# A change to a kernel

A Trainium2 kernel in raw Bass. Each change is traced through the code before it is run; then its result is given, and at the end why.

## The inputs

From the reference program:

~~~python
D_MODEL = 1024
BATCH = 1
SEQ = 256
DEPTH = 1
DEC_BATCH = 1
DEC_SEQ = 64
PAST_LEN = 512
CHUNK = 64
N_META = 16
Q_BLOCK = 128
M_HEADS = 4
M_DK = D_MODEL // M_HEADS
M_DV = D_MODEL // M_HEADS
M_QK = M_HEADS * M_DK
M_V = M_HEADS * M_DV
CONV_W = 4
A_HEADS = 8
NOPE_DIM = 128
ROPE_DIM = 64
V_HEAD = 128
Q_LORA = 3 * D_MODEL // 8
KV_LORA = D_MODEL // 4
ROPE_THETA = 10000.0
ATTN_SCALE = (NOPE_DIM + ROPE_DIM) ** -0.5
N_EXPERTS = 32
TOP_K = 4
D_FF = D_MODEL
SWIGLU_LIMIT = 7.0
SWIGLU_ALPHA = 1.702
MOE_BLOCK = 128
EPS = 1e-6
IN_SIZES = (2 * M_QK, M_V, M_V, M_HEADS, M_HEADS, Q_LORA, KV_LORA, ROPE_DIM, D_MODEL, D_MODEL)
IN_SPLITS = tuple(int(s) for s in np.cumsum(IN_SIZES)[:-1])
D_IN = int(sum(IN_SIZES))
kernel_name = 'hybrid_mlstm_mla_moe_stream_step'
~~~

The reference program's inputs, by name, type and shape:

~~~text
x_prompt: float32 [1, 256, 1024]
x_sample: float32 [1, 64, 1024]
cache_kv_latent: float32 [1, 1, 512, 256]
cache_k_rope: float32 [1, 1, 512, 64]
state_mlstm_C: float32 [1, 1, 4, 256, 256]
state_mlstm_n: float32 [1, 1, 4, 256]
state_mlstm_m: float32 [1, 1, 4]
state_conv: float32 [1, 1, 3, 2048]
meta_tokens: float32 [16, 1024]
g_mix_norm: float32 [1, 1024]
w_in: float32 [1, 1024, 6856]
b_if: float32 [1, 8]
w_conv: float32 [1, 4, 2048]
b_conv: float32 [1, 2048]
g_mh_norm: float32 [1, 1024]
w_proj_a: float32 [1, 1024, 1024]
g_q_norm: float32 [1, 384]
g_kv_norm: float32 [1, 256]
w_uq: float32 [1, 384, 1536]
w_uk: float32 [1, 256, 8, 128]
w_uv: float32 [1, 256, 8, 128]
w_proj_b: float32 [1, 1024, 1024]
w_out: float32 [1, 1024, 1024]
g_ffn_norm: float32 [1, 1024]
w_router: float32 [1, 1024, 32]
b_router: float32 [1, 32]
w_gate_up: float32 [1, 32, 1024, 2048]
b_gate_up: float32 [1, 32, 2048]
w_down: float32 [1, 32, 1024, 1024]
b_down: float32 [1, 32, 1024]
g_final_norm: float32 [1024]
~~~

## The kernel

This version passes the check below. Parts that the changes do not touch are left out, as marked.

~~~python
import concourse.bass as bass
import numpy as np
from concourse import mybir
from contextlib import ExitStack
F32 = mybir.dt.float32
I32 = mybir.dt.int32
U32 = mybir.dt.uint32
ALU = mybir.AluOpType
ACT = mybir.ActivationFunctionType
AX = mybir.AxisListType
D = 1024
KD = D // 128
TS, TM, TX = 64, 16, 256
TP = TM + TX
NT = TS + TP
# ... lines 16 to 20 left out
NOPE, ROPE, KVL, QL = 128, 64, 256, 384
NE, TOPK, BLK = 32, 4, 64
MAXB = NE + NT * TOPK // BLK
NB1 = MAXB + 2
# ... lines 25 to 35 stand in the diff
CONST_N = _at
def constants():
    c = np.zeros((128, CONST_N), np.float32)
    def put(name, a):
        o, n = CONST_AT[name]
        c[:a.shape[0], o:o + n] = a
    put("ident", np.eye(128))
    put("ones", np.ones((128, 128)))
    put("below", np.triu(np.ones((128, 128)), 1))
    half = ROPE // 2
    pos = np.concatenate([TM + PAST + np.arange(TS), np.arange(TP)]).astype(np.float32)
    freq = np.float32(10000.0) ** (-np.arange(half, dtype=np.float32) / np.float32(half))
    ang = (pos[None, :] * freq[:, None].astype(np.float32)).astype(np.float32)
    put("cos", np.concatenate([np.cos(ang), np.cos(ang)]))
    put("sin", np.concatenate([-np.sin(ang), np.sin(ang)]))
    put("swap", np.roll(np.eye(ROPE), half, axis=0))
    mask = np.zeros((64, NT))
    for c0, n in CHUNKS:
        mask[:, c0:c0 + n] = np.where(np.arange(64)[:, None] <= np.arange(n)[None, :], 0.0, NEG)
    put("mask", mask)
    sel = np.zeros((4, 4, 128))
    for h in range(4):
        sel[h, h] = 1
    put("sel", sel.reshape(4, 512))
# ... lines 60 to 66 stand in the diff
    put("tok", first + p - NT)
    put("tok4", TOPK * (first + p - NT) + np.tile(np.arange(TOPK), 3)[None, :])
    put("pad", np.concatenate([NT + p % BLK, 2 * (TOPK * NT + p % BLK) + p // BLK,
                               np.where(p % BLK, 2 * NT, NT - 1)], axis=1))
    return c
PANELS = [("ifq", 0), ("kv", 1), ("uq0", 2), ("ukuv", 3), ("qk0", 0), ("qk1", 1), ("qk2", 0), ("uq1", 2), ("qk3", 1),
# ... lines 73 to 88 left out
        return ("o", 4 * c + s)
    n = 2 * (c - 2) + s // 2
    return ("yb", n) if s % 2 else ("g", 8 + n)
# ... lines 92 to 99 stand in the diff
        for h in (0, 1):
            j += [("qn", hp, h), ("qr", hp, h)]
        j += [mla_fill(hp, "q")] + [("qrs", hp, h) for h in (0, 1)] + [("ql", hp, i) for i in range(4)]
# ... lines 103 to 131 left out
    j += [("pos",), ("cntT",), ("x2T", 2, 0), ("x2T", 2, 1), ("lg", 2), ("pend",), ("tab",), ("be",), ("gT",), ("tab2",)]
# ... lines 133 to 139 left out
def build(nc, i, o, x_rows_dram, y_rows_dram):
    with ExitStack() as ctx:
        def sb(name, shape, dt=F32):
            return ctx.enter_context(nc.sbuf_tensor(name, shape, dt))
        def sem(name):
            return ctx.enter_context(nc.semaphore(name))
        ring = sb("ring", [128, 6 * SLOT])
        r_xt = sb("r_xt", [128, KD * NT])
        r_o = sb("r_o", [128, KD * NT])
        r_kv = sb("r_kv", [128, 3968])
        r_qk = sb("r_qk", [128, 16 * (NT + 3)])
        r_v = sb("r_v", [128, KD * NT])
        r_c = sb("r_c", [128, 4112])
        const = sb("const", [128, CONST_N])
        bgu = sb("bgu", [128, 512])
        vec_rows = sb("vec_rows", [128, 128])
        conv_rows = sb("conv_rows", [48, 128])
        vec = sb("vec", [128, 112])
        convst = sb("convst", [128, 3, 16])
        b_router_b = sb("b_router_b", [128, NE])
        u_pad = sb("u_pad", [128, 2, NT + 6])
        sig = sb("sig", [128, 2, NT + 3])
# ... lines 162 to 168 stand in the diff
        hs = sb("hs", [64, 8, 4])
        nrow = sb("nrow", [8, 2, 128])
        st = sb("st", [128, 2, 8])
        wrow = sb("wrow", [4, 2, NT])
        def cst(name, rows=128):
            at, n = CONST_AT[name]
            return const[0:rows, at:at + n]
        def r3(ap, a):
            return ap.rearrange("p (a b) -> p a b", a=a)
        ident = cst("ident")
# ... lines 179 to 182 left out
        xT = r3(r_xt[:, :], KD)
        qk = r3(r_qk[:, :], 16)
        vT = r3(r_v[:, :], KD)
        oT = r3(ring[:, 3 * SLOT:3 * SLOT + KD * NT], KD)
        cq = r3(r_kv[:, 0:1008], 3)
        lat = r3(r_kv[:, 1008:1680], 2)
        krT = r_kv[0:64, 1680:2016]
        kvrow = r3(r_kv[:, 2016:3296], 4)
# ... lines 191 to 196 stand in the diff
        R_IG, R_LF, R_B, R_A, R_DN, R_WK = (rows4[:, n, :] for n in range(6))
        R_MX, R_WI = wrow[:, 0, :], wrow[:, 1, :]
        krow = r3(scratch[0:64, 0:2048], 2)
# ... lines 200 to 219 left out
        ovT = r3(r_o[:, :], KD)
        mixed = r3(r_kv[:, 0:KD * NT], KD)
        x1 = r3(r_c[:, 0:3072], 3)
        x2 = r3(r_qk[:, 0:3072], 3)
        x2T = r3(r_o[:, :], KD)
        g_ffn_b = r_v[:, 1216:2240]
        g_fin_b = r_xt[:, 0:1024]
        w_rt = r3(r_xt[:, 1024:1280], KD)
        tab_at = [3072]
        def small(n, rows=128):
            a = tab_at[0]
            tab_at[0] += n
            assert tab_at[0] <= 16 * (NT + 3)
            return r_qk[0:rows, a:a + n]
        logit = r3(small(3 * NE), 3)
        top = r3(small(24), 3)
        topi = r3(small(24), 3)
        topif = r3(small(24), 3)
        onehot = small(12 * NE).rearrange("p (t k e) -> p t k e", t=3, k=4)
        chosen = r3(small(3 * NE), 3)
        gate = r3(small(24), 3)
        gsum = small(8)
        posm = r3(small(3 * NE), 3)
        slotc, blkc, valc = small(12), small(12), small(12)
        nblkT, pendT = small(1, NE), small(1, NE)
        cmpT = small(NB1, NE)
        idxf = r3(small(2 * NB1), 2)
        idx = r3(small(2 * NB1), 2)
        now = small(2)
        val4 = small(12)
        gmat = r3(small(3 * NE), 3)
        dest = r3(small(12), 3)
        nblk = small(NE)
        pend = small(NE)
        start = small(NE)
        be = small(NB1)
# ... lines 256 to 262 stand in the diff
        prod = r_o[:, 0:384].rearrange("p (t k e) -> p t k e", t=3, k=4)
        cmp6 = r_v[:, 2240:2240 + NE * 6].rearrange("p (e n) -> p e n", n=6)
        xg = r3(r_kv[:, 0:512], 8)
        hidT = r3(r_kv[:, 512:1024], 4)
        gt = r_kv[:, 1024:1536]
        up = r_kv[:, 2048:2560]
        sg = r_o[:, 0:512]
        gateT = r_o[0:NE, 2048:2048 + NT]
        hid = r_v[:, 0:512]
        xrow = r_v[0:BLK, 1216:2240]
# ... lines 273 to 281 left out
        banks = [ctx.enter_context(nc.psum_tensor(f"bank{b}", [128, 512], F32)) for b in range(8)]
        bank_full = [sem(f"bank_full{b}") for b in range(8)]
        bank_free = [sem(f"bank_free{b}") for b in range(8)]
        def bank(name):
            return banks[JOB[name] % 8]
        def filled(eng, *name):
            n = JOB[name]
            eng.wait_ge(bank_full[n % 8], n // 8 + 1)
        def taken(eng, *name):
            n = JOB[name]
            eng.wait_ge(bank_free[n % 8], n // 8 + 1)
        ld_const, ld_vec, ld_mem, ld_late, ld_ident, ld_bgu = map(sem, (
            "ld_const", "ld_vec", "ld_mem", "ld_late", "ld_ident", "ld_bgu"))
        ld_x = [sem(f"ld_rows{t}") for t in range(3)]
        ld_cache, ld_x1, ld_C, stored_kv = sem("ld_cache"), sem("ld_x1"), sem("ld_C"), sem("stored_kv")
        slot_in = [sem(f"slot_in{n}") for n in range(4)]
        up_in = [sem(f"up_in{n}") for n in range(8)]
        dn_in = [sem(f"dn_in{n}") for n in range(4)]
        (rms_v, rms_s, xn_ready, cq_ready, kv_ready, kr_ready, low_v, low_s, conv_done, sig_ready, qk_ready,
         tail_done, pad_set, ones_set, n_set, lg_d, lg_a, gates_x, gates4, wprev_ready, e_ready, q_scaled, hs_v, hs_s,
         hn_ready, q_ready, pmax, pnorm, mix_a, x1_ss, x1_v, x1_s, x2_ready, chosen_set, gate_x, gate_e, moe_tab,
         stored, stored_c) = map(sem, (
             "rms_v", "rms_s", "xn_ready", "cq_ready", "kv_ready", "kr_ready", "low_v", "low_s", "conv_done",
# ... lines 305 to 311 stand in the diff
             "m_dve", "m_pick", "m_turn", "m_hidT", "fin_v", "fin_ss", "fin_s", "fin_out", "all_out"))
        m_rows_in, m_read = sem("m_rows_in"), sem("m_read")
        x_sent, yrow_free = sem("x_sent"), sem("yrow_free")
        nblkT_set, cmpT_set, gates_norm, inblk_set, tab_d, tab_p, idx_set, table_clear, be_set, idx_now = map(sem, (
            "nblkT_set", "cmpT_set", "gates_norm", "inblk_set", "tab_d", "tab_p", "idx_set", "table_clear", "be_set",
            "idx_now"))
        bd_full, bd_free, pool_goes = sem("bd_full"), sem("bd_free"), sem("pool_goes")
        fin_y = [sem(f"fin_y{n}") for n in range(6)]
        dve_step, act_step = sem("dve_step"), sem("act_step")
# ... lines 321 to 325 left out
        in_at = {"ifq": (4096, 392), "kv": (4488, 320)}
# ... lines 327 to 332 left out
        PV, loads, need = {}, {}, {}
        slot_sum = [0] * 4
        for name, p in PANELS:
            if name in in_at:
                at, n = in_at[name]
                PV[name] = r3(pslot(p, 8 * n), 8)
                loads[name] = [(PV[name], w_in[:, :, at:at + n])]
            elif name[:2] in sq_w:
                PV[name] = r3(pslot(p, 4096), 8)
                c = int(name[2])
                loads[name] = [(PV[name], sq_w[name[:2]][:, :, 512 * c:512 * c + 512])]
            elif name[:2] == "uq":
                PV[name] = r3(pslot(p, 3 * 768), 3)
                c = int(name[2])
                loads[name] = [(PV[name], i["w_uq"][0].rearrange("(k p) c -> p k c", p=128)[
                    :, :, 768 * c:768 * c + 768])]
            else:
                v = pslot(p, 4096)
                PV["uk"], PV["uv"] = r3(v[:, 0:2048], 2), r3(v[:, 2048:4096], 2)
                loads[name] = [(PV[w], i["w_" + w][0].rearrange("(k p) h n -> p k (h n)", p=128))
# ... lines 353 to 355 left out
        def panel_here(eng, name):
            eng.wait_ge(slot_in[dict(PANELS)[name]], need[name])
        gu = i["w_gate_up"][0].rearrange("e (k p) f -> p e k f", p=128)
        dn = i["w_down"][0].rearrange("e (h j p) f -> p e h j f", p=128, h=2)
        block = ctx.enter_context(nc.Block())
        @block.sync
        def _(sp):
# ... lines 363 to 369 left out
                slot = dict(PANELS)[name]
                for dst, src in loads[name]:
                    sp.dma_start(dst, src).then_inc(slot_in[slot], 16)
# ... lines 373 to 380 stand in the diff
                         ).then_inc(ld_cache, 16)
            sp.dma_start(cache_row[:, :, 256:320], i["cache_k_rope"][0, 0].rearrange("(t p) r -> p t r", p=128)
                         ).then_inc(ld_cache, 16)
            panel("uq0")
            panel("ukuv")
            sp.dma_start(b_router_b[:, :], i["b_router"].broadcast_to([128, NE])).then_inc(ld_mem, 16)
            filled(sp, "cq", 2)
            panel("qk0")
# ... lines 389 to 395 stand in the diff
            filled(sp, "qr", 1, 1)
            panel("uq1")
            filled(sp, "qk", 7)
# ... lines 399 to 431 left out
            sp.dma_start(g_ffn_b, i["g_ffn_norm"].broadcast_to([128, D])).then_inc(ld_late, 16)
# ... lines 433 to 452 left out
            with sp.Fori(1, NE) as e:
                before = sp.value_load(firsti[0:1, bass.ds(e, 1)].bitcast(I32), min_val=0, max_val=MAXB)
                for k in range(8):
                    sp.wait_ge(m_up, before * 8 + k + 1)
# ... lines 457 to 479 left out
        @block.tensor
        def _(pe):
            def begin(*name):
                n = JOB[name]
                if n >= 8:
                    pe.wait_ge(bank_free[n % 8], n // 8)
                return banks[n % 8]
            def end(ins, *name):
                ins.then_inc(bank_full[JOB[name] % 8], 1)
# ... lines 489 to 496 left out
            b = begin("vecT")
            end(turn(b[:, 0:NVEC], vec_rows[0:NVEC, :]), "vecT")
            b = begin("convT")
            end(turn(b[:, 0:48], conv_rows[:, :]), "convT")
            for t, (c0, n) in enumerate(ROWS):
                pe.wait_ge(xn_ready, t + 1)
                for s in range(2):
                    b = begin("xT", t, s)
                    for k in range(4):
                        ins = turn(b[:, n * k:n * k + n], xn_rows[0:n, t, 128 * (4 * s + k):128 * (4 * s + k) + 128])
                    end(ins, "xT", t, s)
            def project(name, panel, at, m, src=xT, kk=KD):
                b = begin(*name)
                end(group(b[0:m, 0:NT], [(PV[panel][:, k, at:at + m], src[:, k, :]) for k in range(kk)]), *name)
            for t in range(3):
# ... lines 512 to 525 stand in the diff
                turn(b[:, 0:128], cache_row[:, t, 0:128])
                turn(b[:, 128:256], cache_row[:, t, 128:256])
                end(turn(b[0:64, 256:384], cache_row[:, t, 256:320]), "cacheT", t)
            pe.wait_ge(ld_const, 16)
            for name, lo, hi in (("ssq", 0, 3), ("ssk", 3, 5)):
# ... lines 531 to 537 stand in the diff
                if name is None:
                    return
                kind, n = name
                panel = {"qk": f"qk{n // 4}", "v": f"v{n // 4}", "o": f"o{n // 4}", "g": f"g{n // 4}",
                         "ya": f"pa{n // 4}", "yb": f"pb{n // 4}"}[kind]
                panel_here(pe, panel)
                project(name, panel, 128 * (n % 4), 128, {"ya": oT, "yb": ovT}.get(kind, xT))
# ... lines 545 to 547 left out
            for t, (c0, m) in enumerate(KEYS):
                b = begin("kvrow", t)
                turn(b[0:m, 0:128], lat[:, 0, c0:c0 + m])
                turn(b[0:m, 128:256], lat[:, 1, c0:c0 + m])
                end(turn(b[0:m, 256:320], krT[:, c0:c0 + m]), "kvrow", t)
            pe.wait_ge(gates4, 1)
            b = begin("cols")
            for c, (c0, m) in enumerate(CHUNKS):
                for q, row in enumerate((R_A, R_DN, R_WK)):
                    at = 12 * c + 4 * q
                    ins = turn(b[0:m, at:at + 4], row[:, c0:c0 + m])
            end(ins, "cols")
            for t in range(4):
                taken(pe, "cacheT", t)
                taken(pe, "kvrow", t)
            panel_here(pe, "ukuv")
            for hp in range(4):
                b = begin("ukT", hp)
                for h in (0, 1):
                    for r in (0, 1):
                        at = 128 * (2 * hp + h)
                        ins = turn(b[:, 256 * h + 128 * r:256 * h + 128 * r + 128], PV["uk"][:, r, at:at + 128])
                end(ins, "ukT", hp)
                w = f"uq{hp // 2}"
                panel_here(pe, w)
                for h in (0, 1):
                    at = 192 * (2 * (hp % 2) + h)
                    project(("qn", hp, h), w, at, 128, cq, 3)
                    project(("qr", hp, h), w, at + 128, 64, cq, 3)
                fill(mla_fill(hp, "q"))
                for h in (0, 1):
                    taken(pe, "qr", hp, h)
                    b = begin("qrs", hp, h)
                    end(group(b[0:64, 0:NT], [(cst("swap", 64), qx[:, h, :])]), "qrs", hp, h)
                taken(pe, "ukT", hp)
# ... lines 583 to 754 left out
            def count(t):
                n = ROWS[t][1]
                pe.wait_ge(chosen_set, t + 1)
                pe.matmul(pos[:, NE * t:NE * t + NE], cst("below")[0:n, :], chosen[0:n, t, :], start=(t == 0), stop=True,
                          skip_group_check=True)
                ins = pe.matmul(pos[:, NE * (t + 1):4 * NE].rearrange("p (a e) -> p a e", e=NE), cst("ones")[0:n, :],
                                chosen[0:n, t:t + 1, :].broadcast_to([n, 3 - t, NE]), start=(t == 0), stop=(t == 2),
                                skip_group_check=True)
# ... lines 763 to 765 left out
                if t == 2:
                    end(ins, "cntT")
# ... lines 768 to 773 left out
            b = begin("pend")
            end(group(b[0:NE, 0:1], [(cst("below")[0:NE, 0:NE], nblkT[:, :])]), "pend")
# ... lines 776 to 779 left out
            b = begin("tab")
            end(group(b[0:BLK, 0:2 * NB1], pairs), "tab")
            pe.wait_ge(cmpT_set, 1)
            b = begin("be")
            end(group(b[:, 0:NB1], [(cst("ones")[0:NE, :], cmpT[:, :])]), "be")
            pe.wait_ge(gates_set, 1)
            b = begin("gT")
            for t, (c0, m) in enumerate(ROWS):
                ins = turn(b[0:NE, c0:c0 + m], gmat[0:m, t, :])
            end(ins, "gT")
            b = begin("tab2")
            end(group(b[BLK:2 * BLK, 0:2 * NB1], pairs), "tab2")
            taken(pe, "gT")
# ... lines 793 to 795 left out
            for s in range(2):
                b = begin("bd", 0, s)
                end(down_bias(b, 0, s), "bd", 0, s)
            xt_bank, ht_bank, gate_bank, up_bank, out_bank = (banks[n] for n in range(5))
            def tokens_turned():
                for k in range(8):
                    ins = turn(xt_bank[:, BLK * k:BLK * k + BLK], xrow[:, 128 * k:128 * k + 128])
                ins.then_inc(m_gath, 1)
            pe.wait_ge(moe_tab, 1)
            for name in ("pos", "cntT", "pend", "be", "tab", "gT", "tab2"):
                taken(pe, name)
            for s in range(2):
                taken(pe, "bd", 0, s)
            nb = pe.value_load(nbi[0:1, 0:1].bitcast(I32), min_val=NE, max_val=MAXB)
            pe.wait_ge(m_xrow, 16)
# ... lines 811 to 820 stand in the diff
                w = up_w(k)
                if k < 7:
                    for q in range(4):
                        ins = pe.matmul(half(gate_bank if q < 2 else up_bank, q % 2), xg[:, k, :],
                                        w[:, 512 * q:512 * q + 512], start=False, stop=False, skip_group_check=True)
                    ins.then_inc(m_up, 1)
                    return
                for bank_, q0, done in ((gate_bank, 0, m_gate), (up_bank, 2, m_up)):
                    for t in range(2):
                        ins = pe.matmul(half(bank_, t), xg[:, 7, :], w[:, 512 * (q0 + t):512 * (q0 + t) + 512],
                                        start=False, stop=True, skip_group_check=True)
                    ins.then_inc(done, 1)
            def hidden_turned(b):
                pe.wait_ge(m_hid, b + 1)
                for j in range(4):
                    ins = turn(ht_bank[:, 128 * j:128 * j + 128], hid[:, 128 * j:128 * j + 128])
                ins.then_inc(m_turn, 1)
            def down(j, e):
                pe.wait_ge(dn_in[j], 16 * e + 16)
                w = dn_w(j)
                for h in range(2):
                    for t in range(2):
                        ins = pe.matmul(half(out_bank, t), hidT[:, j, BLK * h:BLK * h + BLK],
                                        w[:, h, 512 * t:512 * t + 512], start=(j == 0 and h == 0),
# ... lines 845 to 851 stand in the diff
            for n, (t, s) in enumerate([(t, s) for t in (1, 2) for s in range(2)]):
                down_bias(banks[4 + n], t, s).then_inc(bd_full, 1)
            pe.wait_ge(bd_free, 1)
            last = pe.snap(nb - 1)
            with pe.Fori(0, last) as b:
                e = pe.value_load(bei[0:1, bass.ds(b, 1)].bitcast(I32), min_val=0, max_val=NE - 1)
                e1 = pe.value_load(bei[0:1, bass.ds(pe.snap(b + 1), 1)].bitcast(I32), min_val=0, max_val=NE - 1)
# ... lines 859 to 867 stand in the diff
                down(0, e)
                down(1, e)
                gate_up(0, e1)
                down(2, e)
                gate_up(1, e1)
                down(3, e)
                for k in range(2, 8):
                    gate_up(k, e1)
            pe.wait_ge(m_xrow, 16 * nb + 16)
            pe.sem_inc(m_rows_in, 1)
            tokens_turned()
            hidden_turned(last)
# ... lines 880 to 883 left out
        @block.scalar
        def _(act):
            steps = [0]
            def step(ins):
                steps[0] += 1
                ins.then_inc(act_step, 1)
                act.wait_ge(act_step, steps[0])
            def take(ins, *name):
                n = JOB[name]
                ins.then_inc(bank_free[n % 8], 1)
                act.wait_ge(bank_free[n % 8], n // 8 + 1)
            def signal(ins, s, v):
                ins.then_inc(s, 1)
                act.wait_ge(s, v)
            def copy(out, src, scale=1.0):
                return act.activation(out, src, ACT.Copy, scale=scale)
# ... lines 900 to 913 left out
                act.wait_ge(rms_v, t + 1)
                signal(act.activation(ss[0:n, t:t + 1], ss[0:n, t:t + 1], ACT.Sqrt), rms_s, 4 + t)
            filled(act, "vecT")
# ... lines 917 to 922 stand in the diff
            signal(act.activation(R_MX, R_MX, ACT.Ln), lg_a, 2)
            for n in range(3):
                filled(act, "cq", n)
                signal(act.activation(sq[:, n, :], bank(("cq", n))[:, 0:NT], ACT.Square), cq_ready, n + 1)
                take(copy(cq[:, n, :], bank(("cq", n))[:, 0:NT], vec[:, V_GQ + n:V_GQ + n + 1]), "cq", n)
            act.wait_ge(gates_x, 1)
            step(act.activation(R_WI, R_WI, ACT.Exp, scale=-1.0))
            step(act.activation(R_DN, R_DN, ACT.Exp, scale=-1.0))
            signal(act.activation(R_WK, R_WK, ACT.Exp), gates4, 1)
            for n in range(2):
# ... lines 933 to 940 stand in the diff
                step(copy(cache_lat[:, :, 128 * t:128 * t + 128], p[:, 0:256].rearrange("p (r t) -> p r t", r=2)))
                take(copy(cache_kr[:, 128 * t:128 * t + 128], p[0:64, 256:384]), "cacheT", t)
            for n, r in enumerate((rq, rk)):
                act.wait_ge(low_v, n + 1)
                signal(act.activation(r, r, ACT.Sqrt), low_s, n + 1)
            def sigmoid_qk(n):
# ... lines 947 to 949 left out
                signal(act.activation(sig[:, n % 2, :], qk[:, n, :], ACT.Sigmoid), sig_ready, n + 1)
            act.wait_ge(pad_set, 1)
            def fill(name):
# ... lines 953 to 956 left out
                if kind == "qk":
# ... lines 958 to 962 left out
                    step(copy(u_pad[:, n % 2, 0:3], convst[:, :, n]))
                    step(copy(u_pad[:, n % 2, 3:67], p[:, 0:64]))
                    take(copy(u_pad[:, n % 2, 70:342], p[:, 64:NT]), *name)
                elif kind == "v":
# ... lines 967 to 969 left out
                    take(copy(vT[:, n, :], p[:, 0:NT]), *name)
                elif kind == "o":
                    filled(act, *name)
                    take(act.activation(oT[:, n, :], p[:, 0:NT], ACT.Sigmoid), *name)
                elif kind == "g":
# ... lines 975 to 978 left out
                    take(act.activation(sig[:, n % 2, 0:NT], p[:, 0:NT], ACT.Sigmoid), *name)
            fill(("qk", 0))
            for t, (c0, m) in enumerate(KEYS):
                filled(act, "kvrow", t)
                take(copy(kvrow[0:m, t, :], bank(("kvrow", t))[0:m, 0:320]), "kvrow", t)
# ... lines 984 to 1036 left out
            for c, (c0, m) in enumerate(CHUNKS):
                if c:
                    taken(act, "s", c - 1)
                for h in range(4):
                    signal(act.activation(wexp[0:m, h, 0:m], emat[0:m, h, c0:c0 + m], ACT.Exp,
                                          bias=colT[0:m, c, 0, h:h + 1]), e_ready, 4 * c + h + 1)
# ... lines 1043 to 1058 left out
                for h in range(4):
# ... lines 1060 to 1062 left out
                    take(copy(num[0:m, c % 2, h, :], p[0:m, 0:257]), "num", c, h)
# ... lines 1064 to 1068 left out
                if c in (0, 5):
                    filled(act, "nT", c)
                    take(copy(nrow[:, c // 5, :], bank(("nT", c))[0:8, 0:128]), "nT", c)
            for n in range(8):
                fill(("g", n))
            def norm_x1(t):
                n = ROWS[t][1]
                taken(act, "out", t, 0)
                taken(act, "out", t, 1)
# ... lines 1078 to 1081 left out
            def x2_turned(t):
                c0, m = ROWS[t]
                for s in range(2):
                    filled(act, "x2T", t, s)
                    take(copy(x2T[:, 4 * s:4 * s + 4, c0:c0 + m],
# ... lines 1087 to 1095 left out
            take(copy(gateT, bank(("gT",))[0:NE, 0:NT]), "gT")
            act.wait_ge(moe_tab, 1)
            nb = act.value_load(nbi[0:1, 0:1].bitcast(I32), min_val=NE, max_val=MAXB)
            def tokens():
                return copy(xg[:, :, :], banks[0][:, :].rearrange("p (k s) -> p k s", k=8))
# ... lines 1101 to 1108 stand in the diff
                copy(hidT[:, :, :], banks[1][:, :].rearrange("p (j s) -> p j s", j=4)).then_inc(m_hidT, 1)
                act.wait_ge(m_down, 4 * b + 4)
                copy(yrow, banks[4][:, :]).then_inc(m_yrow, 1)
# ... lines 1112 to 1120 left out
        @block.vector
        def _(dve):
            steps = [0]
            def step(ins):
                steps[0] += 1
                ins.then_inc(dve_step, 1)
                dve.wait_ge(dve_step, steps[0])
            def take(ins, *name):
                n = JOB[name]
                ins.then_inc(bank_free[n % 8], 1)
                dve.wait_ge(bank_free[n % 8], n // 8 + 1)
            def signal(ins, s, v):
                ins.then_inc(s, 1)
                dve.wait_ge(s, v)
            def ts(out, a, s1, op0, s2=None, op1=ALU.bypass):
                return dve.tensor_scalar(out, a, s1, s2, op0, op1)
            def tt(out, a, b, op):
                return dve.tensor_tensor(out, a, b, op)
            def stt(out, a, s, b, op0, op1):
                return dve.scalar_tensor_tensor(out=out, in0=a, scalar=s, in1=b, op0=op0, op1=op1)
            for t, (_, n) in enumerate(ROWS):
                dve.wait_ge(rms_s, t + 1)
                signal(ts(ss[0:n, t:t + 1], ss[0:n, t:t + 1], 1.0 / D, ALU.mult, EPS, ALU.add), rms_v, t + 1)
            for t, (_, n) in enumerate(ROWS):
                dve.wait_ge(rms_s, 4 + t)
                step(dve.reciprocal(ss[0:n, t:t + 1], ss[0:n, t:t + 1]))
                signal(ts(xn_rows[0:n, t, :], x_rows[0:n, t, :], ss[0:n, t:t + 1], ALU.mult), xn_ready, t + 1)
            taken(dve, "vecT")
            for t, (c0, m) in enumerate(ROWS):
                for s in range(2):
                    filled(dve, "xT", t, s)
                    g = vec[:, V_GMIX + 4 * s:V_GMIX + 4 * s + 4].unsqueeze(2).broadcast_to([128, 4, m])
# ... lines 1153 to 1165 stand in the diff
            dve.wait_ge(lg_a, 1)
            signal(ts(R_MX, R_MX, 1.0, ALU.add), lg_d, 2)
            dve.wait_ge(lg_a, 2)
            step(tt(R_LF, R_B, R_MX, ALU.subtract))
            for c0, m in CHUNKS:
                s = slice(c0, c0 + m)
                step(dve.tensor_tensor_scan(R_B[:, s], cst("ones", 4)[:, 0:m], R_LF[:, s], 0.0, ALU.mult, ALU.add))
            step(tt(R_A, R_IG, R_B, ALU.subtract))
            for c, (c0, m) in enumerate(CHUNKS):
# ... lines 1175 to 1177 left out
                step(tt(mst[:, new:new + 1], R_B[:, e], R_MX[:, e], ALU.add))
                step(ts(R_WI[:, s], R_MX[:, s], mst[:, c:c + 1], ALU.subtract))
                step(ts(R_WK[:, s], R_A[:, s], R_MX[:, e], ALU.subtract))
            signal(tt(R_DN, R_B, R_MX, ALU.add), gates_x, 1)
            for n, (name, r, w) in enumerate((("ssq", rq, QL), ("ssk", rk, KVL))):
                filled(dve, name)
                ins = ts(r, bank((name,))[:, 0:NT], 1.0 / w, ALU.mult, EPS, ALU.add)
                take(ins, name)
                signal(ts(ss[:, 15:16], r[:, 0:1], 1.0, ALU.mult), low_v, n + 1)
            filled(dve, "krs")
            take(tt(kr_tmp, bank(("krs",))[0:64, 0:NT], cst("sin", 64), ALU.mult), "krs")
            step(tt(krT, kr_raw, cst("cos", 64), ALU.mult))
            signal(tt(krT, krT, kr_tmp, ALU.add), kr_ready, 1)
# ... lines 1191 to 1193 left out
            for n in range(2):
                signal(stt(lat[:, n, :], lat[:, n, :], vec[:, V_GKV + n:V_GKV + n + 1], rk, ALU.mult, ALU.mult),
# ... lines 1196 to 1202 left out
            def conv_silu(n):
                taken(dve, "qk", n)
# ... lines 1205 to 1207 left out
                step(ts(qk[:, n, :], u[:, 0:339], w(0), ALU.mult, vec[:, V_BCONV + n:V_BCONV + n + 1], ALU.add))
                for j in (1, 2):
                    step(stt(qk[:, n, :], u[:, j:j + 339], w(j), qk[:, n, :], ALU.mult, ALU.add))
# ... lines 1211 to 1397 left out
            step(tt(gate[:, :, 0:4], gate[:, :, 0:4], gsum[:, 0:3].unsqueeze(2).broadcast_to([128, 3, 4]), ALU.mult))
# ... lines 1399 to 1401 left out
            thr = cst("thr")
            take(tt(cmp6[0:NE, 0, :], bank(("cntT",))[0:NE, 0:1].broadcast_to([NE, 6]), thr[0:NE, :], ALU.is_gt), "cntT")
            signal(dve.tensor_reduce(nblkT, cmp6[0:NE, 0, :], AX.X, ALU.add), nblkT_set, 1)
            step(tt(cmp6, pos[:, 3 * NE:4 * NE].unsqueeze(2).broadcast_to([128, NE, 6]),
                    thr.unsqueeze(1).broadcast_to([128, NE, 6]), ALU.is_gt))
            step(dve.tensor_reduce(nblk, cmp6, AX.X, ALU.add))
            step(dve.tensor_tensor_scan(pend, cst("ones")[:, 0:NE], nblk, 0.0, ALU.mult, ALU.add))
            step(tt(start, pend, nblk, ALU.subtract))
            take(stt(posm, start.unsqueeze(1).broadcast_to([128, 3, NE]), float(BLK),
                     pos[:, 0:3 * NE].rearrange("p (t e) -> p t e", t=3), ALU.mult, ALU.add), "pos")
            step(tt(prod, onehot, posm.unsqueeze(2).broadcast_to([128, 3, 4, NE]), ALU.mult))
            step(dve.tensor_reduce(dest, prod, AX.X, ALU.add))
            d12 = dest.rearrange("p t k -> p (t k)")
            step(ts(blkc, d12, 1.0 / BLK, ALU.mult, -0.4921875, ALU.add))
            step(ts(blkc, blkc, 12582912.0, ALU.add))
            step(ts(blkc, blkc, 12582912.0, ALU.subtract))
            step(stt(slotc, blkc, -float(BLK), d12, ALU.mult, ALU.add))
            step(tt(valc, cst("tok"), slotc, ALU.subtract))
            signal(tt(inblk, cst("block").unsqueeze(1).broadcast_to([128, 12, NB1]),
                      blkc.unsqueeze(2).broadcast_to([128, 12, NB1]), ALU.is_equal), inblk_set, 1)
            step(tt(val4, cst("tok4"), slotc, ALU.subtract))
            step(tt(spread[:, :, NB1:2 * NB1], inblk, val4.unsqueeze(2).broadcast_to([128, 12, NB1]), ALU.mult))
            signal(tt(inslot, cst("slot").unsqueeze(1).broadcast_to([128, 12, BLK]),
                      slotc.unsqueeze(2).broadcast_to([128, 12, BLK]), ALU.is_equal), tab_d, 1)
            filled(dve, "pend")
            take(tt(pendT, bank(("pend",))[0:NE, 0:1], nblkT, ALU.add), "pend")
            signal(ts(cmpT, cst("block", NE), pendT, ALU.is_ge), cmpT_set, 1)
            step(tt(prod, onehot, gate[:, :, 0:4].unsqueeze(3).broadcast_to([128, 3, 4, NE]), ALU.mult))
            signal(dve.tensor_reduce(gmat, prod.rearrange("p t k e -> p t e k"), AX.X, ALU.add), gates_set, 1)
            step(ts(start[0:1, :], start[0:1, :], 1.0, ALU.subtract, 0.0, ALU.max))
# ... lines 1432 to 1435 left out
            step(ts(idxf[0:BLK, 0, :], tab[0:BLK, 0:NB1], cst("pad", BLK)[:, 0:1], ALU.add, cst("pad", BLK)[:, 2:3],
                    ALU.min))
            signal(dve.tensor_copy(idx[0:BLK, 0, :].bitcast(U32), idxf[0:BLK, 0, :]), idx_set, 1)
            filled(dve, "be")
# ... lines 1440 to 1447 stand in the diff
                    cst("pad")[BLK:128, 1:2], ALU.add), "tab2")
            signal(dve.tensor_copy(idx[:, 1, :].bitcast(U32), idxf[:, 1, :]), idx_set, 2)
            for s in range(2):
                filled(dve, "bd", 0, s)
                x = x1[:, 0, 512 * s:512 * s + 512]
                take(tt(x, bank(("bd", 0, s))[:, :], x, ALU.add), "bd", 0, s)
            for n, (t, s) in enumerate([(t, s) for t in (1, 2) for s in range(2)]):
                m = ROWS[t][1]
                x = x1[0:m, t, 512 * s:512 * s + 512]
                dve.wait_ge(bd_full, n + 1)
                signal(tt(x, banks[4 + n][0:m, :], x, ALU.add), bd_free, n + 1)
# ... lines 1459 to 1472 stand in the diff
                dve.wait_ge(m_hid, b + 1)
                dve.wait_ge(m_pick, b + 2)
                dve.wait_ge(moe_tab, 1)
                dve.nop()
            for t, (_, m) in enumerate(ROWS):
                for k in range(4):
# ... lines 1479 to 1481 left out
                    ins = stt(x1[0:m, t, :], y, gate[0:m, t, k:k + 1], x1[0:m, t, :], ALU.mult, ALU.add)
# ... lines 1483 to 1488 left out
                signal(ts(r, r, 1.0 / D, ALU.mult, EPS, ALU.add), fin_v, 2 * t + 2)
                dve.wait_ge(fin_s, t + 1)
                step(dve.reciprocal(r, r))
                signal(stt(x1[0:m, t, :], x1[0:m, t, :], r, g_fin_b[0:m, :], ALU.mult, ALU.mult), fin_out, t + 1)
# ... lines 1493 to 1498 stand in the diff
                taken(pool, "kvrow", t)
                if t < 3:
# ... lines 1501 to 1505 left out
            for n in range(16):
                taken(pool, "qk", n)
# ... lines 1508 to 1512 left out
            taken(pool, "convrow")
# ... lines 1514 to 1516 left out
            for w, name in enumerate(("s_m", "p_m")):
                pool.dma_start(o[name][0].rearrange("b h -> h b"), mst[:, 8 - 2 * w:9 - 2 * w],
                               allow_slow_non_contiguous=True).then_inc(stored, 16)
            for c, w in ((0, "s"), (5, "p")):
                for n in range(8):
                    taken(pool, "upd", c, n)
                store(o[w + "_C"][0, 0].rearrange("h (b p) e -> p (h b) e", p=128), C[:, :, 0:256], stored_c)
                taken(pool, "nT", c)
# ... lines 1525 to 1529 left out
            pool.tensor_tensor(spread[:, :, 0:NB1], inblk, valc.unsqueeze(2).broadcast_to([128, 12, NB1]), ALU.mult
                               ).then_inc(tab_p, 1)
            def rows_in(column):
                pool.indirect_dma_start(xrow, None, x_rows_dram[:, :],
                                        bass.IndirectOffsetOnAxis(ap=column[0:BLK, :].bitcast(U32), axis=0),
# ... lines 1535 to 1594 left out
~~~

## The check

Each version is built for the chip and then run in the instruction-level simulator with its race detector on. The run must end, and the outputs must be finite and agree with the reference within bounds. A version can fail by a data race, a semaphore race, a deadlock, NaN or inf, wrong values, a read of memory that it has not written, or a refusal by the build. The simulator fills memory that was never written with NaN and refuses most reads of bytes that still belong to an earlier tile.

## Change 1, to the kernel above

~~~diff
--- before.py
+++ after.py
@@ -25,11 +25,12 @@
 SCALE = float(np.float32((NOPE + ROPE) ** -0.5))
 EPS = 1e-6
 LIMIT, ALPHA = 7.0, 1.702
+SIG_LIMIT = float(1.0 / (1.0 + np.exp(-LIMIT * ALPHA)))
 NEG = -1e30
 CONST_AT = {}
 _at = 0
 for _name, _n in [("ident", 128), ("ones", 128), ("below", 128), ("cos", NT), ("sin", NT), ("swap", 64),
-                  ("mask", NT), ("sel", 4 * 128), ("expert", NE), ("block", NB1), ("lane", 4),
+                  ("mask", NT), ("sel", 4 * 128), ("expert", NE), ("block", NB1), ("lane", 1),
                   ("slot", BLK), ("thr", 6), ("tok", 12), ("pad", 3), ("tok4", 12)]:
     CONST_AT[_name] = (_at, _n)
     _at += _n
@@ -60,7 +61,7 @@
     put("expert", np.tile(np.arange(NE), (128, 1)))
     put("block", np.tile(np.arange(NB1), (128, 1)))
     p = np.arange(128)[:, None]
-    put("lane", p - 32 * np.arange(4)[None, :])
+    put("lane", p % 32)
     put("slot", np.tile(np.arange(BLK), (128, 1)))
     put("thr", np.tile(np.array([-1] + [BLK * n for n in range(1, 6)]), (128, 1)))
     first = np.repeat([c0 for c0, _ in ROWS], TOPK)[None, :]
@@ -92,8 +93,8 @@
 def job_list():
     j = [("vecT",), ("convT",)]
     j += [("xT", t, s) for t in range(3) for s in range(2)]
-    j += [("ig",), ("fg",)] + [("cq", i) for i in range(3)]
-    j += [("ckv", 0), ("ckv", 1), ("kr",)] + [("cacheT", t) for t in range(4)] + [("ssq",), ("ssk",), ("krs",)]
+    j += [("cq", 0), ("igfr",), ("cq", 1), ("cq", 2)]
+    j += [("ckv", 0), ("ckv", 1)] + [("cacheT", t) for t in range(4)] + [("ssq",), ("ssk",), ("krs",)]
     j += [("qk", 0)] + [("kvrow", t) for t in range(4)] + [("cols",)]
     for hp in range(4):
         j += [("ukT", hp)]
@@ -162,7 +163,7 @@
         tail = sb("tail", [128, 2, 3, 16])
         tailrow = sb("tailrow", [96, 128])
         ss = sb("ss", [128, 16])
-        b_if = sb("b_if", [4, 2])
+        b_if = sb("b_if", [36, 1])
         mst = sb("mst", [4, 16])
         wprev = sb("wprev", [128, 4, 6])
         colT = sb("colT", [64, 6, 3, 4])
@@ -191,6 +192,7 @@
         rq = r_kv[:, 3296:3632]
         rk = r_kv[:, 3632:3968]
         sq = r3(r_v[:, 0:5 * NT], 5)
+        w_if = r3(r_qk[:, 4880:4880 + 512], KD)
         kr_raw = r_v[0:64, 5 * NT:6 * NT]
         kr_tmp = r_v[0:64, 6 * NT:7 * NT]
         rows4 = r3(r_o[0:4, :], 8)
@@ -256,7 +258,7 @@
         bei = small(NB1)
         nbi = small(2)
         firsti = small(NE)
-        pick = r3(small(4 * BLK), 4)
+        pick = small(BLK)
         inslot = r3(r_kv[:, 0:12 * BLK], 12)
         inblk = r3(r_kv[:, 1536:1536 + 12 * NB1], 12)
         spread = r3(r_o[:, 384:384 + 24 * NB1], 12)
@@ -305,7 +307,8 @@
              "sig_ready", "qk_ready", "tail_done", "pad_set", "ones_set", "n_set", "lg_d", "lg_a", "gates_x", "gates4",
              "wprev_ready", "e_ready", "q_scaled", "hs_v", "hs_s", "hn_ready", "q_ready", "pmax", "pnorm", "mix_a",
              "x1_ss", "x1_v", "x1_s", "x2_ready", "chosen_set", "gate_x", "gate_e", "moe_tab", "stored", "stored_c"))
-        m_glu, gates_set = sem("m_glu"), sem("gates_set")
+        m_glu, gates_set, kr_in = sem("m_glu"), sem("gates_set"), sem("kr_in")
+        w_if_set = sem("w_if_set")
         (m_xrow, m_gath, m_xg, m_gt, m_sig, m_hid, m_yrow, m_gate, m_up, m_down, m_store, m_dve, m_pick, m_turn, m_hidT,
          fin_v, fin_ss, fin_s, fin_out, all_out) = map(sem, (
              "m_xrow", "m_gath", "m_xg", "m_gt", "m_sig", "m_hid", "m_yrow", "m_gate", "m_up", "m_down", "m_store",
@@ -373,8 +376,9 @@
             panel("ifq")
             panel("kv")
             sp.dma_start(const[:, 128:CONST_N], i["consts"][:, 128:CONST_N]).then_inc(ld_const, 16)
-            sp.dma_start(b_if[:, :], i["b_if"].rearrange("a (j h) -> h (a j)", h=4),
-                         allow_slow_non_contiguous=True).then_inc(ld_mem, 16)
+            for j in range(2):
+                sp.dma_start(b_if[32 * j:32 * j + 4, :], i["b_if"][:, 4 * j:4 * j + 4].rearrange("a h -> h a"),
+                             allow_slow_non_contiguous=True).then_inc(ld_mem, 16)
             sp.dma_start(mst[:, 0:1], i["state_mlstm_m"].rearrange("a b h -> h (a b)"),
                          allow_slow_non_contiguous=True).then_inc(ld_mem, 16)
             sp.dma_start(cache_row[:, :, 0:256], i["cache_kv_latent"][0, 0].rearrange("(t p) r -> p t r", p=128)
@@ -389,7 +393,7 @@
             for q in range(4):
                 sp.dma_start(bgu[32 * q:32 * q + 32, :], i["b_gate_up"][0][:, 512 * q:512 * q + 512]
                              ).then_inc(ld_bgu, 16)
-            filled(sp, "kr")
+            filled(sp, "ckv", 1)
             panel("qk1")
             filled(sp, "qk", 3)
             panel("qk2")
@@ -512,14 +516,19 @@
                 for s in range(2):
                     taken(pe, "xT", t, s)
             panel_here(pe, "ifq")
-            project(("ig",), "ifq", 0, 4)
-            project(("fg",), "ifq", 4, 4)
-            for n in range(3):
+            project(("cq", 0), "ifq", 8, 128)
+            panel_here(pe, "kv")
+            pe.wait_ge(w_if_set, 3)
+            b = begin("igfr")
+            for k in range(KD):
+                for row, w in ((0, w_if[:, k, :]), (64, PV["kv"][:, k, 256:320])):
+                    ins = pe.matmul(b[row:row + 64, 0:NT], w, xT[:, k, :], start=(k == 0), stop=(k == KD - 1),
+                                    skip_group_check=True)
+            end(ins, "igfr")
+            for n in range(1, 3):
                 project(("cq", n), "ifq", 8 + 128 * n, 128)
-            panel_here(pe, "kv")
             for n in range(2):
                 project(("ckv", n), "kv", 128 * n, 128)
-            project(("kr",), "kv", 256, 64)
             pe.wait_ge(ld_cache, 32)
             for t in range(4):
                 b = begin("cacheT", t)
@@ -531,7 +540,7 @@
                 pe.wait_ge(cq_ready, hi)
                 b = begin(name)
                 end(group(b[:, 0:NT], [(cst("ones"), sq[:, k, :]) for k in range(lo, hi)]), name)
-            taken(pe, "kr")
+            pe.wait_ge(kr_in, 1)
             b = begin("krs")
             end(group(b[0:64, 0:NT], [(cst("swap", 64), kr_raw)]), "krs")
             def fill(name):
@@ -811,10 +820,11 @@
             tokens_turned()
             def half(bank, t):
                 return bank[BLK * t:BLK * t + BLK, :]
-            def bias(b):
+            def bias(b, quarters):
                 pe.wait_ge(m_pick, b + 1)
-                for q in range(4):
-                    pe.matmul(half(gate_bank if q < 2 else up_bank, q % 2), pick[:, q, :], bgu[:, :],
+                for q in quarters:
+                    pe.matmul(half(gate_bank if q < 2 else up_bank, q % 2), pick[32 * q:32 * q + 32, :],
+                              bgu[32 * q:32 * q + 32, :],
                               start=True, stop=False, skip_group_check=True)
             def gate_up(k, e):
                 pe.wait_ge(up_in[k], 16 * e + 16)
@@ -845,7 +855,7 @@
                                         stop=(j == 3 and h == 1), skip_group_check=True)
                 ins.then_inc(m_down, 1)
             pe.wait_ge(ld_bgu, 64)
-            bias(0)
+            bias(0, (0, 1, 2, 3))
             pe.wait_ge(m_xg, 1)
             for k in range(8):
                 gate_up(k, 0)
@@ -859,9 +869,12 @@
                 pe.wait_ge(m_xrow, 16 * b + 32)
                 pe.sem_inc(m_rows_in, 1)
                 tokens_turned()
+                pe.wait_ge(m_gt, b + 1)
+                pe.wait_ge(m_sig, b + 1)
+                bias(b + 1, (0, 1))
+                hidden_turned(b)
                 pe.wait_ge(m_read, b + 1)
-                bias(b + 1)
-                hidden_turned(b)
+                bias(b + 1, (2, 3))
                 pe.wait_ge(m_hidT, b + 1)
                 pe.wait_ge(yrow_free, b + 1)
                 pe.wait_ge(m_xg, b + 2)
@@ -917,6 +930,8 @@
             take(copy(vec[:, 0:NVEC], bank(("vecT",))[:, 0:NVEC]), "vecT")
             filled(act, "convT")
             take(copy(convst[:, :, :], bank(("convT",))[:, 0:48].rearrange("p (j c) -> p j c", j=3)), "convT")
+            filled(act, "igfr")
+            signal(copy(kr_raw, bank(("igfr",))[64:128, 0:NT]), kr_in, 1)
             act.wait_ge(lg_d, 1)
             signal(act.activation(R_MX, R_A, ACT.Exp), lg_a, 1)
             act.wait_ge(lg_d, 2)
@@ -933,8 +948,6 @@
                 filled(act, "ckv", n)
                 signal(act.activation(sq[:, 3 + n, :], bank(("ckv", n))[:, 0:NT], ACT.Square), cq_ready, n + 4)
                 take(copy(lat[:, n, :], bank(("ckv", n))[:, 0:NT]), "ckv", n)
-            filled(act, "kr")
-            take(copy(kr_raw, bank(("kr",))[0:64, 0:NT]), "kr")
             for t in range(4):
                 filled(act, "cacheT", t)
                 p = bank(("cacheT", t))
@@ -1101,8 +1114,8 @@
             act.wait_ge(m_gath, 1)
             signal(tokens(), m_xg, 1)
             with act.Fori(0, nb) as b:
-                act.wait_ge(m_gt, b + 1)
-                act.activation(sg, gt, ACT.Sigmoid, scale=ALPHA).then_inc(m_sig, 1)
+                act.wait_ge(m_gate, b + 1)
+                act.activation(sg, banks[2][:, :], ACT.Sigmoid, scale=ALPHA).then_inc(m_sig, 1)
                 act.wait_ge(m_gath, b + 2)
                 tokens().then_inc(m_xg, 1)
                 act.wait_ge(m_turn, b + 1)
@@ -1153,13 +1166,13 @@
                     take(tt(xT[:, 4 * s:4 * s + 4, c0:c0 + m],
                             bank(("xT", t, s))[:, 0:4 * m].rearrange("p (k t) -> p k t", k=4), g, ALU.mult),
                          "xT", t, s)
-            dve.wait_ge(ld_mem, 48)
+            dve.wait_ge(ld_mem, 64)
             dve.wait_ge(ld_const, 16)
             step(dve.memset(mst[:, 1:2], 0.0))
-            filled(dve, "ig")
-            take(ts(R_IG, bank(("ig",))[0:4, 0:NT], b_if[:, 0:1], ALU.add), "ig")
-            filled(dve, "fg")
-            take(ts(R_LF, bank(("fg",))[0:4, 0:NT], b_if[:, 1:2], ALU.add), "fg")
+            filled(dve, "igfr")
+            step(ts(R_IG, bank(("igfr",))[0:4, 0:NT], b_if[0:4, :], ALU.add))
+            dve.wait_ge(kr_in, 1)
+            take(ts(R_LF, bank(("igfr",))[32:36, 0:NT], b_if[32:36, :], ALU.add), "igfr")
             step(ts(R_B, R_LF, 0.0, ALU.min))
             step(ts(R_A, R_LF, 0.0, ALU.max))
             signal(tt(R_A, R_B, R_A, ALU.subtract), lg_d, 1)
@@ -1440,8 +1453,8 @@
             take(ts(be, bank(("be",))[:, 0:NB1], float(NE - 1), ALU.min), "be")
             signal(dve.tensor_copy(bei[0:1, :].bitcast(I32), be[0:1, :]), moe_tab, 1)
             dve.wait_ge(stored, 16 * 6)
-            lane = cst("lane").unsqueeze(2).broadcast_to([128, 4, BLK])
-            signal(ts(pick[:, :, :], lane, be[:, 0:1], ALU.is_equal), m_pick, 1)
+            lane = cst("lane").broadcast_to([128, BLK])
+            signal(ts(pick, lane, be[:, 0:1], ALU.is_equal), m_pick, 1)
             take(ts(idxf[0:BLK, 1, :], tab[0:BLK, NB1:2 * NB1], 2.0, ALU.mult, cst("pad", BLK)[:, 1:2], ALU.add), "tab")
             filled(dve, "tab2")
             take(ts(idxf[BLK:128, 1, :], bank(("tab2",))[BLK:128, NB1:2 * NB1], 2.0, ALU.mult,
@@ -1459,14 +1472,15 @@
             nb = dve.value_load(nbi[0:1, 0:1].bitcast(I32), min_val=NE, max_val=MAXB)
             dve.wait_ge(moe_tab, 1)
             with dve.Fori(0, nb) as b:
+                dve.wait_ge(m_up, 8 * b + 1)
+                ts(pick, lane, be[:, bass.ds(dve.snap(b + 1), 1)], ALU.is_equal).then_inc(m_pick, 1)
                 dve.wait_ge(m_gate, b + 1)
                 ts(gt, banks[2][:, :], LIMIT, ALU.min).then_inc(m_gt, 1)
-                ts(pick[:, :, :], lane, be[:, bass.ds(dve.snap(b + 1), 1)], ALU.is_equal).then_inc(m_pick, 1)
                 dve.wait_ge(m_up, 8 * b + 8)
                 ts(up, banks[3][:, :], LIMIT, ALU.min, -LIMIT, ALU.max).then_inc(m_read, 1)
                 dve.wait_ge(m_sig, b + 1)
                 dve.wait_ge(m_gt, b + 1)
-                tt(gt, gt, sg, ALU.mult).then_inc(m_dve, 1)
+                stt(gt, sg, SIG_LIMIT, gt, ALU.min, ALU.mult).then_inc(m_dve, 1)
                 dve.wait_ge(m_read, b + 1)
                 dve.wait_ge(m_dve, b + 1)
                 stt(hid, up, 1.0, gt, ALU.add, ALU.mult).then_inc(m_hid, 1)
@@ -1493,6 +1507,11 @@
         @block.gpsimd
         def _(pool):
             pool.memset(u_pad[:, :, 67:70], 0.0).then_inc(pad_set, 1)
+            pool.memset(w_if, 0.0).then_inc(w_if_set, 1)
+            panel_here(pool, "ifq")
+            pool.wait_ge(w_if_set, 1)
+            pool.tensor_copy(w_if[:, :, 0:4], PV["ifq"][:, :, 0:4]).then_inc(w_if_set, 1)
+            pool.tensor_copy(w_if[:, :, 32:36], PV["ifq"][:, :, 4:8]).then_inc(w_if_set, 1)
             def store(dst, src, s=stored):
                 pool.dma_start(dst, src).then_inc(s, 16)
             for t, (c0, m) in enumerate(KEYS):
~~~

### Trace

1. Inventory.
 - Constants: `SIG_LIMIT` is added. "lane" shrinks from 4 columns to 1 and holds p % 32.
 - Jobs: "ig", "fg" and "kr" merge into "igfr", and cq 0 moves first.
 - Buffers: `b_if` becomes [36,1], `w_if` is a view of `r_qk` 4880:5392, and `pick` is [128,64].
 - Semaphores `kr_in` and `w_if_set` are new. `ld_mem` on DVE goes from 48 to 64.
 - SP: two `b_if` DMAs. The gate before panel qk1 is now ckv 1.
 - PE: igfr runs as two 64-row column tiles. `bias` runs per quarter with K=32, split around `hidden_turned`.
 - ACT: the kr copy comes earlier. The loop sigmoid reads `banks[2]` after `m_gate`.
 - DVE: R_IG and R_LF come from igfr, the `pick` write moves up, and the product uses `stt` with min.
 - Pool: builds `w_if`.

2. Job numbers. vecT 0, convT 1, xT 2-7, cq0 8, igfr 9, cq1 10, cq2 11, ckv 12-13, cacheT 14-17, ssq 18, ssk 19, krs 20, qk0 21. Igfr sits in bank 1 and needs convT's take, which ACT does before `filled(act, "igfr")`. CacheT 3 (17, bank 1) needs igfr's single `take`, count 2, on DVE. CacheT 2 (16, bank 0) needs cq0's take. ACT reaches that after `lg_d` 2, which needs only igfr and `kr_in`. No cycle appears. Later jobs all shift by two, so their mutual distances stay.

3. Who writes `w_if`? Pool's memset gives `w_if_set` 1, and the two copies write columns 0:4 and 32:36, giving 3. PE waits for 3. The wait for 1 can be met only by the memset, since the copies follow it. Size: 8 x 64 = 512, ending at 5392 of 16 x 339 = 5424. The view overlaps qk slots 14 and 15, whose convolution follows their own PE jobs, which come after igfr. Any other early alias of that range would be in left-out lines.

4. Could slot 0 be reloaded under Pool's read? SP reloads it after `filled(sp, "cq", 2)`. Cq 2 follows igfr on PE, and igfr waited for both copies. Slot 1 reloads after ckv 1, now the last reader of "kv", since igfr is earlier. Both loads are safe.

5. Igfr on the array: outputs at rows 0:64 and 64:128 use separate quadrants, so each `start` clears only its own bits. Input gates land on rows 0:4, forget gates on 32:36, kr on 64:128. `b_if[32:36]` starts on the same partition as its tensor input. ACT reads rows 64:128 of bank 1 while DVE may read rows 0:4. The Trainium skill (PSUM page) measures different quadrants of one bank as clean. DVE waits for `kr_in` before the take, so ACT is done before the bank is freed.

6. `ld_mem`: b_if 2 x 16, mst 16, router 16 make 64, the new wait. PE's krs waits for `kr_in`, whose copy fills `kr_raw`. These counts agree.

7. Bias values: `pick[32q+e, s]` is 1 when e equals the block's expert, and `bgu` rows 32q:32q+32 hold quarter q. Each K=32 product gives that expert's quarter, the same value as before. Row starts 0/32/64/96 are legal. Quarters 0 and 1 share bank 2 from different row tiles but write different partition halves. Quarters 2 and 3 do the same in bank 3, so no bank x quadrant is shared between those row tiles.

8. Is `pick` overwritten too early? `m_up` rises by 7 for k=0..6 and by 1 at k=7. At b=0 DVE waits for 1, given by gate_up(0, 0) after all four bias matmuls. At b=5 it waits for 41, given after both halves of bias(5). PE matmuls complete in order, so the reads are over. At the last b = nb-1 the wait 8nb-7 is also met, and the column is nb at most MAXB, inside NB1 = MAXB+2. `m_pick` reaches b+2 as bias(b+1) needs.

9. Bank 2 against the next bias: PE waits for `m_gt` b+1 and `m_sig` b+1, so both readers finish. Bank 3 keeps `m_read` before quarters 2 and 3. The PE overwrite is ordered.

10. `sg` lost ACT's wait on `m_gt`. For b=1 ACT waits for `m_gate` 2. PE makes that after `hidden_turned(0)`, which waited for `m_hid` 1, itself after `m_dve` 1, the read of `sg`. On trip 0 `sg` overlays `prod`, whose last read precedes `gates_set`, and ACT has waited for `moe_tab`. That closes it. Values: sigmoid is increasing, so min(sigmoid(1.702 g), SIG_LIMIT) equals the old sigmoid of the clamped gate.

11. What orders the two readers of bank 2? ACT: `act.wait_ge(m_gate, b + 1)` then `act.activation(sg, banks[2][:, :], ...)`. DVE: `dve.wait_ge(m_gate, b + 1)` then `ts(gt, banks[2][:, :], LIMIT, ALU.min)`. On trip 0 both pass when `m_gate` becomes 1; at b=5 both pass at 6; at nb-1 both pass at nb. Each reads all 128 partitions and 512 columns. Formerly ACT waited for `m_gt` and read `gt` in SBUF, so only DVE touched the bank.

12. Could another wait separate them? DVE's `m_sig` wait comes after its bank read, and ACT has no `m_gt` wait left. DVE's `m_up` wait of 8b+1 is already met by the time `m_gate` rises. ACT's previous `yrow` copy may delay it by chance but is no order. The Trainium skill's PSUM page counts ScalarE-read with VectorE-read on one bank x quadrant as a collision, with wrong data read. Here all four quadrants coincide.

13. Weighing. The staging, the job renumbering, the `pick` recycling and the `sg` reuse all close. The one open pair is the unordered ACT and DVE read of bank 2 in every block. Both start from the same semaphore value, so overlap is the expected schedule. The doubt is whether the checker treats two reads as a bank conflict; if it does not, nothing else printed fails. The forecast is a PSUM bank conflict at the first expert block.

Verdict before the run: it fails with a data race (chance of passing: 42 in 100).

### Result

The version failed with a data race.

~~~text
PsumBankConflict: PSUM bank conflict (core 0): DVE READ(bank2) and the earlier Activation READ(bank2) both use PSUM bank 2, partitions 0-31, and nothing orders them: the earlier instruction is Activation instruction #417 and engine DVE is only synchronized with Activation instructions through #416.
Prior Instruction I-3927 : ACT Activation wait:S[m_gate]>=R[Activation_tmp_3924] out=[dt.float32@r_o_set:[[2688, 128], [1, 512]]] in=[dt.float32@bank2_set:[[512, 128], [1, 512]], 0, 1.702, 0] func=ActivationFunctionType.Sigmoid  update:S[m_sig]++1
Current Instruction I-5614 : DVE TensorScalarPtr wait:S[m_gate]>=R[DVE_tmp_5611] out=[dt.float32@r_kv_set+1024:[[3968, 128], [1, 512]]] in=[dt.float32@bank2_set:[[512, 128], [1, 512]], 7] op0=AluOpType.min reverse0=False op1=AluOpType.bypass reverse1=False apply_transpose=False is_tensor_scalar_addr=False is_scalar_tensor_tensor=False is_tensor_tensor_scan=False negate_second_output=False  update:S[m_gt]++1
~~~

## Trying a fix

Steps 11 and 12 found this: I-3927 on ACT and I-5614 on DVE both read bank2 behind `m_gate`, unordered. The repair must order them. ACT waiting for `m_gt` does so in one line, and the sigmoid still reads the bank.

~~~diff
--- before.py
+++ after.py
@@ -1115,5 +1115,5 @@
             signal(tokens(), m_xg, 1)
             with act.Fori(0, nb) as b:
-                act.wait_ge(m_gate, b + 1)
+                act.wait_ge(m_gt, b + 1)
                 act.activation(sg, banks[2][:, :], ACT.Sigmoid, scale=ALPHA).then_inc(m_sig, 1)
                 act.wait_ge(m_gath, b + 2)
~~~

`m_gt` reaches b+1 only when DVE's read of bank 2 is complete, and that read waited for `m_gate`, so ACT still follows the matmuls. PE overwrites the bank after both `m_gt` and `m_sig`. DVE needs `m_sig` only after raising `m_gt`, so no cycle arises. The counts stay unchanged. The remaining risk is a later fault hidden by the first block's stop, in the split bias or the recycled `pick`; both close on paper. Chance of passing: 87 in 100.

The patched version passed the check.

The run confirms that the one wait orders the two reads and the check found no fault behind the first block's stop; the patched version was not run on a chip. The patch cures the fault. It gives up the overlap of the sigmoid with DVE's clamp, while ACT still reads bank 2 directly. Making DVE wait for `m_sig` before its read would be another place; no run tested it.

## Why change 1 failed

Two engines whose accesses to one PSUM bank and quadrant nothing orders conflict even when both only read. The rule comes from the message and from the Trainium skill's PSUM page, which measured ScalarE-read with VectorE-read raising `PSUM_COLLISION`, readers mostly getting wrong data. On a chip the failing version could get wrong data wherever the reads overlap. Before the change ACT read `gt` in SBUF after `m_gt`, so DVE was the only reader of bank 2.

The trace in hindsight. The forecast before the first run was right. Steps 11 and 12 decided it.

Step 2 is false in `lg_d` 2 "needs only igfr and `kr_in`": DVE first waits for `ld_mem` 64 and `ld_const` 16 too. No cycle follows from these.

Step 10 names only `prod` under `sg`; `spread` starts at column 384 of `r_o`, under `sg`'s columns 384 to 511. PE's "tab2" product precedes `m_gate` in its order, so its conclusion stands, as far as `pairs`, whose definition is in left-out lines, shows the last read of `spread`.

Step 11's "only DVE touched the bank" holds for readers only, since PE's matmuls write it.

Step 3 leaves other early aliases of `w_if` to left-out lines. Step 13's doubt whether two reads count is settled by the message. The patched version keeps the igfr staging, the K=32 bias products, the early `pick` write and the `SIG_LIMIT` product, which passed together in the simulator.

To carry over. When a change gives an engine a new access to a PSUM bank, as when its input moves from an SBUF copy to the bank it was copied from, check that the access is ordered against every other engine's access to that bank and quadrant, reads against reads included.
